# Feed-forward trunk with a causal convolution layer and a differential attention layer

A Trainium2 kernel in Tile, and a series of changes to it. Each change is traced through the code, then its result is given.

The kernel keeps the activations in eight SBUF tiles `x[k]` of [128, 544] and runs feed-forward, convolution, feed-forward, feed-forward, attention and feed-forward blocks over them. Weight chunks arrive through `wraw` on the Sync queue, ScalarE and VectorE split each into a rounded part and a residual, and `mm3` sums three TensorE products in PSUM. In `conv`, channel tiles 0 to 3 take 31 VectorE taps each from the list `taps`, while tiles 4 to 7 are rearranged through DRAM into `X` tiles and multiplied on TensorE by streamed `wt` slabs. The code stands inside `with tc.manual_schedule():`; tile dependences and the reuse of each tag's slots order the engines, and a pool holds its space for as long as its `with` is open.

## The inputs

The reference program's inputs, by name, type and shape:

~~~text
x_prompt: float32 [1, 512, 1024]
x_sample: float32 [1, 32, 1024]
cache_k: float32 [1, 1, 128, 16, 64]
cache_v: float32 [1, 1, 128, 8, 128]
state_conv: float32 [1, 1, 30, 1024]
ffn1_norm: float32 [2, 1024]
ffn1_w_gate: float32 [2, 1024, 2816]
ffn1_w_up: float32 [2, 1024, 2816]
ffn1_w_down: float32 [2, 2816, 1024]
mix_norm: float32 [2, 1024]
ffn2_norm: float32 [2, 1024]
ffn2_w_gate: float32 [2, 1024, 2816]
ffn2_w_up: float32 [2, 1024, 2816]
ffn2_w_down: float32 [2, 2816, 1024]
conv_w_pw1: float32 [1, 1024, 2048]
conv_b_pw1: float32 [1, 2048]
conv_w_dw: float32 [1, 31, 1024]
conv_b_dw: float32 [1, 1024]
conv_ln_g: float32 [1, 1024]
conv_ln_b: float32 [1, 1024]
conv_w_pw2: float32 [1, 1024, 1024]
conv_b_pw2: float32 [1, 1024]
attn_w_qkv: float32 [1, 1024, 3072]
attn_lambda_q1: float32 [1, 64]
attn_lambda_k1: float32 [1, 64]
attn_lambda_q2: float32 [1, 64]
attn_lambda_k2: float32 [1, 64]
attn_subln: float32 [1, 128]
attn_w_o: float32 [1, 1024, 1024]
final_norm: float32 [1024]
~~~

## The kernel

This version passes the check below.

~~~python
import math
from contextlib import ExitStack
import concourse.bass as bass
import concourse.tile as tile
from concourse import mybir
from concourse._compat import with_exitstack
from concourse.masks import make_identity
F32 = mybir.dt.float32
F32R = mybir.dt.float32r
AF = mybir.ActivationFunctionType
ALU = mybir.AluOpType
AX = mybir.AxisListType
P = 128
NPR = 512
NSM = 32
T = NPR + NSM
HT = T // 2
DM = 1024
KD = DM // P
DFF = 2816
KF = DFF // P
NH = 8
PAST = 128
CW = 31
ST = CW - 1
UE = ST + NPR + ST + NSM
EPS = 1e-6
LI = 0.8 - 0.6 * math.exp(-0.3)
BIG = -float(2.0 ** 100)
DCH = (8, 7, 7)
V_F1 = 0
V_MIX = 16
V_F2 = 32
V_FIN = 48
V_BPW1 = 56
V_BDW = 72
V_LNG = 80
V_LNB = 88
V_BPW2 = 96
V_SUB = 104
V_LAM = 105
V_DW = 109
V_BDX = V_DW + KD * CW
V_N = V_BDX + 4 * KD
SCHED_P = ((3, "sa0"), (4, "sb0"), (7, "sa1"), (8, "sb1"), (9, "tr0"), (12, "sa2"), (13, "sb2"),
           (14, "tr1"), (16, "sa3"), (18, "sb3"), (17, "tr2"), (21, "tr3"))
SCHED_V = (10, 23)
SCHED_S = (5, 6, 9, 13)
SCHED_N = ((15, "a", 0), (16, "b", 0), (26, "a", 1), (27, "b", 1))
D_T = (0, 1, 2, 3)
P_T = (4, 5, 6, 7)
NU = (NPR + 2 * 32) // 4
NX = NU + 8
NJ = 9
@with_exitstack
def trunk_kernel(ctx, tc, xT, ckT, cv, stT, stP, wtp, vec, gu0, dn0, pw1, pw2, gu1, dn1,
                 gu2, dn2, qkv, wo, gu3, dn3, yT, kT, vT, cpT, csT):
    nc = tc.nc
    const = ctx.enter_context(tc.tile_pool(name="const", bufs=1))
    xp = ctx.enter_context(tc.tile_pool(name="xp", bufs=1))
    wraw = ctx.enter_context(tc.tile_pool(name="wraw", bufs=3))
    wsp = ctx.enter_context(tc.tile_pool(name="wsp", bufs=3))
    tp = ctx.enter_context(tc.tile_pool(name="tp", bufs=2))
    def f32(t):
        return t.bitcast(F32)
    def halves(t):
        return t.rearrange("p (a n) -> p a n", a=2)
    vecs = const.tile([P, V_N], F32, name="vecs")
    ident = const.tile([P, P], F32, name="ident")
    ones_d = const.tile([P, P], F32, name="ones_d")
    ones_e = const.tile([P, P], F32, name="ones_e")
    one_1 = const.tile([64, P], F32, name="one_1")
    eps_t = const.tile([P, 1], F32, name="eps_t")
    ones_m = const.tile([P, P], F32, name="ones_m")
    sel = const.tile([P, 64], F32, name="sel")
    neglam = const.tile([P, 1], F32, name="neglam")
    lamcol = const.tile([P, 1], F32, name="lamcol")
    subc = const.tile([P, 1], F32, name="subc")
    lprod = const.tile([64, 2], F32, name="lprod")
    lexp = const.tile([P, 2], F32, name="lexp")
    x = [xp.tile([P, T], F32, name=f"x{k}") for k in range(KD)]
    def vcol(c):
        return vecs[:, c:c + 1]
    chunks = []
    def add_rows(ap):
        for m in range(ap.shape[0]):
            chunks.append((ap[m], ap.shape[2]))
    def add_down(ap):
        for o in range(KD):
            c = 0
            for n in DCH:
                chunks.append((ap[o, :, c * P:(c + n) * P], n * P))
                c += n
    for g, d, mid in ((gu0, dn0, (pw1, pw2)), (gu1, dn1, ()), (gu2, dn2, (qkv, wo)), (gu3, dn3, ())):
        add_rows(g)
        add_down(d)
        for w in mid:
            add_rows(w)
    WMAX = 1024
    RAWB, LOOK = 3, 2
    raw_t, spl_t = {}, {}
    pos = {"load": 0, "split": 0, "get": 0}
    def w_load():
        i = pos["load"]
        if i >= len(chunks):
            return
        ap, n = chunks[i]
        t = wraw.tile([P, WMAX], F32, tag="wr", name="wr")
        nc.sync.dma_start(out=t[:, :n], in_=ap)
        raw_t[i] = t
        pos["load"] += 1
    def w_split():
        i = pos["split"]
        if i >= len(chunks):
            return
        n = chunks[i][1]
        r = raw_t.pop(i)
        hi = wsp.tile([P, WMAX], F32R, tag="whi", name="whi")
        lo = wsp.tile([P, WMAX], F32R, tag="wlo", name="wlo")
        nc.scalar.activation(out=hi[:, :n], in_=r[:, :n], func=AF.Copy)
        nc.vector.tensor_tensor(out=lo[:, :n], in0=r[:, :n], in1=f32(hi[:, :n]), op=ALU.subtract)
        spl_t[i] = (hi, lo)
        pos["split"] += 1
        w_load()
    def w_get(look=LOOK):
        i = pos["get"]
        pos["get"] += 1
        while pos["split"] <= min(i + look, len(chunks) - 1):
            w_split()
        return spl_t.pop(i)
    def mm3(ps, w, c, xh, xl, first, last):
        hi, lo = w
        a = c * P
        wh, wl = hi[:, a:a + P], lo[:, a:a + P]
        for s in range(2):
            nc.tensor.matmul(out=ps[:, s, :HT], lhsT=wh, rhs=xh[:, s * HT:(s + 1) * HT],
                             start=first, stop=False)
        for s in range(2):
            nc.tensor.matmul(out=ps[:, s, :HT], lhsT=wh, rhs=xl[:, s * HT:(s + 1) * HT],
                             start=False, stop=False)
        for s in range(2):
            nc.tensor.matmul(out=ps[:, s, :HT], lhsT=wl, rhs=xh[:, s * HT:(s + 1) * HT],
                             start=False, stop=last)
    def pv(ps):
        return ps[:, :, :HT]
    xh, xl = {}, {}
    nst = {}
    def norm_tile(k, gc, split=True, sq=True):
        if split:
            h = xp.tile([P, T], F32R, tag=f"xh{k}", name=f"xh{k}")
            l = xp.tile([P, T], F32R, tag=f"xl{k}", name=f"xl{k}")
            nc.scalar.activation(out=h, in_=x[k], func=AF.Copy, scale=vcol(gc + k))
            nc.vector.scalar_tensor_tensor(out=l, in0=x[k], scalar=vcol(gc + k), in1=f32(h),
                                           op0=ALU.mult, op1=ALU.subtract)
            xh[k], xl[k] = h, l
        if sq:
            norm_sq(k)
    def norm_sq(k):
        if k == 0:
            nst["acc"] = tp.tile([P, T], F32, tag="acc", name="acc", bufs=1)
            nc.scalar.activation(out=nst["acc"], in_=x[k], func=AF.Square)
        else:
            sq = tp.tile([P, T], F32, tag="sq", name="sq", bufs=1)
            nc.scalar.activation(out=sq, in_=x[k], func=AF.Square)
            nc.vector.tensor_tensor(out=nst["acc"], in0=nst["acc"], in1=sq, op=ALU.add)
    def bcast_sum(ps, lhs, src, n=T):
        if n == T:
            for s in range(2):
                nc.tensor.matmul(out=ps[:, s, :HT], lhsT=lhs, rhs=src[:, s * HT:(s + 1) * HT],
                                 start=True, stop=True)
        else:
            nc.tensor.matmul(out=ps, lhsT=lhs, rhs=src, start=True, stop=True)
    def norm_fin(ps, table=AF.Silu):
        bcast_sum(ps, ones_d, nst["acc"])
        r = tp.tile([P, T], F32, tag="r", name="r", bufs=1)
        nc.scalar.activation(out=halves(r), in_=pv(ps), func=AF.Sqrt, bias=eps_t)
        if table is not None:
            nc.scalar.preload_act_table(table)
        nc.vector.reciprocal(out=r, in_=r)
        nst["r"] = r
    def split(src, h, l):
        nc.scalar.activation(out=h, in_=src, func=AF.Copy)
        nc.vector.tensor_tensor(out=l, in0=src, in1=f32(h), op=ALU.subtract)
    def proj(ps, w, last=None):
        for k in range(KD):
            mm3(ps, w, k, xh[k], xl[k], k == 0, k == KD - 1)
    def ffn(alloc, done, first=False):
        with tc.tile_pool(name="hp", bufs=1) as hp:
            hh, hl = [], []
            for m in range(KF):
                pg = alloc()
                w = w_get()
                if m == 0 and first:
                    for k in range(KD):
                        norm_sq(k)
                proj(pg, w)
                if m == 0 and not first:
                    norm_fin(alloc())
                pu = alloc()
                w = w_get()
                proj(pu, w)
                if m == 0 and first:
                    norm_fin(alloc())
                r = halves(nst["r"])
                g = tp.tile([P, T], F32, tag="g", name="g")
                u = tp.tile([P, T], F32, tag="u", name="u")
                nc.vector.tensor_tensor(out=halves(g), in0=pv(pg), in1=r, op=ALU.mult)
                nc.scalar.activation(out=g, in_=g, func=AF.Silu)
                nc.vector.tensor_tensor(out=halves(u), in0=pv(pu), in1=r, op=ALU.mult)
                nc.vector.tensor_tensor(out=g, in0=g, in1=u, op=ALU.mult)
                h = hp.tile([P, T], F32R, name=f"hh{m}")
                l = hp.tile([P, T], F32R, name=f"hl{m}")
                split(g, h, l)
                hh.append(h)
                hl.append(l)
            for o in range(KD):
                ps = alloc()
                k = 0
                for n in DCH:
                    w = w_get()
                    for c in range(n):
                        mm3(ps, w, c, hh[k], hl[k], k == 0, k == KF - 1)
                        k += 1
                nc.vector.scalar_tensor_tensor(out=halves(x[o]), in0=pv(ps), scalar=0.5, in1=halves(x[o]),
                                               op0=ALU.mult, op1=ALU.add)
                done(o)
    def conv(alloc, next_gc):
        with tc.tile_pool(name="cp", bufs=1) as cp, \
             tc.tile_pool(name="dp", bufs=1, space=bass.MemoryType.DRAM) as dp:
            conv_body(alloc, next_gc, cp, dp)
    def conv_body(alloc, next_gc, cp, dp):
        NO = UE - ST
        taps = []
        u_t, c_t, x_t = {}, {}, {}
        wt = {}
        wtn = [0]
        def ct(tag, shape, dt=F32, bufs=1):
            return cp.tile(shape, dt, tag=tag, name=tag, bufs=bufs)
        def wt_load():
            i = wtn[0]
            if i < 4 * len(P_T):
                t = ct("wt", [P, NJ * P], bufs=3)
                nc.sync.dma_start(out=t, in_=wtp[i])
                wt[i] = t
                wtn[0] += 1
        def pop(n):
            for _ in range(min(n, len(taps))):
                taps.pop(0)()
        def queue_taps(j):
            e = u_t[j]
            acc = []
            def tap(t):
                if t == 0:
                    acc.extend((ct(f"c{j}", [P, NO]), ct("acc1", [P, NO])))
                    c_t[j] = acc[0]
                a = acc[t % 2]
                wcol = vcol(V_DW + j * CW + t)
                if t < 2:
                    nc.vector.tensor_scalar(out=a, in0=e[:, t:t + NO], scalar1=wcol, scalar2=None, op0=ALU.mult)
                else:
                    nc.vector.scalar_tensor_tensor(out=a, in0=e[:, t:t + NO], scalar=wcol, in1=a,
                                                   op0=ALU.mult, op1=ALU.add)
            for t in range(CW):
                taps.append(lambda t=t: tap(t))
            taps.append(lambda: nc.vector.scalar_tensor_tensor(out=acc[0], in0=acc[0], scalar=vcol(V_BDW + j),
                                                               in1=acc[1], op0=ALU.add, op1=ALU.add))
        def segs(j, dst):
            c = c_t[j]
            if j in D_T:
                return [(dst[:, 0:NPR], c[:, 0:NPR]), (dst[:, NPR:T], c[:, NPR + ST:NO])]
            out = []
            for d0, d1, n0, n1 in ((0, NPR, 0, 128), (NPR, T, 136, 144)):
                out.append((dst[:, d0:d1].rearrange("q (n p) -> q n p", p=4),
                            c[:, :, n0:n1].rearrange("q p n -> q n p")))
            return out
        def pw1_pair(j, first):
            pg = alloc()
            proj(pg, w_get())
            if first:
                norm_fin(alloc(), AF.Sigmoid)
            r = halves(nst["r"])
            a = tp.tile([P, T], F32, tag="u", name="a")
            g = tp.tile([P, T], F32, tag="g", name="g")
            nc.vector.tensor_tensor(out=halves(g), in0=pv(pg), in1=r, op=ALU.mult)
            nc.scalar.activation(out=g, in_=g, func=AF.Sigmoid, bias=vcol(V_BPW1 + KD + j))
            pop(5)
            pa = alloc()
            proj(pa, w_get())
            nc.vector.tensor_tensor(out=halves(a), in0=pv(pa), in1=r, op=ALU.mult)
            if j in D_T:
                e = ct(f"u{j}", [P, UE])
                nc.gpsimd.memset(e[:, 0:ST], 0.0)
                nc.gpsimd.dma_start(out=e[:, ST + NPR:2 * ST + NPR], in_=stT[:, j, :])
                for d0, s0, n in ((ST, 0, NPR), (2 * ST + NPR, NPR, NSM)):
                    nc.vector.scalar_tensor_tensor(out=e[:, d0:d0 + n], in0=a[:, s0:s0 + n],
                                                   scalar=vcol(V_BPW1 + j), in1=g[:, s0:s0 + n],
                                                   op0=ALU.add, op1=ALU.mult)
                nc.gpsimd.dma_start(out=cpT[:, j, :], in_=e[:, NPR:NPR + ST])
                nc.gpsimd.dma_start(out=csT[:, j, :], in_=e[:, UE - ST:UE])
                u_t[j] = e
                queue_taps(j)
            else:
                e = ct(f"u{j}", [P, 4, NU])
                nc.gpsimd.dma_start(out=e[:, :, 128:136], in_=stP[:, j])
                for d0, s0, n in ((0, 0, 128), (136, NPR, 8)):
                    nc.vector.scalar_tensor_tensor(out=e[:, :, d0:d0 + n].rearrange("q s n -> q n s"),
                                                   in0=a[:, s0:s0 + 4 * n].rearrange("q (n s) -> q n s", s=4),
                                                   scalar=vcol(V_BPW1 + j),
                                                   in1=g[:, s0:s0 + 4 * n].rearrange("q (n s) -> q n s", s=4),
                                                   op0=ALU.add, op1=ALU.mult)
                d = dp.tile([4, 4, 32, NU], F32, tag="du", name="du", bufs=2)
                for q in range(4):
                    nc.sync.dma_start(out=d[q].rearrange("s c n -> c s n"), in_=e[32 * q:32 * q + 32])
                xt = ct("X", [P, 4, NX], bufs=3)
                nc.gpsimd.memset(xt[:, :, 0:8], 0.0)
                nc.sync.dma_start(out=xt[:, :, 8:NX], in_=d.rearrange("g s c n -> (s c) g n"))
                x_t[j] = xt
                cs = ct("cs", [P, 64], bufs=2)
                for z, n0 in ((0, 120), (32, 136)):
                    nc.gpsimd.tensor_copy(out=cs[:, z:z + 32].rearrange("q (n s) -> q n s", s=4),
                                          in_=e[:, :, n0:n0 + 8].rearrange("q s n -> q n s"))
                nc.gpsimd.dma_start(out=cpT[:, j, :], in_=cs[:, 2:32])
                nc.gpsimd.dma_start(out=csT[:, j, :], in_=cs[:, 34:64])
            pop(5)
        def pconv(j):
            ps = alloc()
            xt = x_t.pop(j)
            cv_sb = ct("cvP", [P, 4, NU], bufs=2)
            b = 4 * P_T.index(j)
            for q in range(4):
                o = ps[:, q // 2, (q % 2) * 256:(q % 2) * 256 + NU]
                w = wt.pop(b + q)
                for t in range(NJ):
                    nc.tensor.matmul(out=o, lhsT=w[:, t * P:(t + 1) * P], rhs=xt[:, q, t:t + NU],
                                     start=t == 0, stop=t == NJ - 1)
                wt_load()
                nc.scalar.activation(out=cv_sb[:, q, :], in_=o, func=AF.Identity, bias=vcol(V_BDX + 4 * j + q))
            d = dp.tile([4, 4, 32, NU], F32, tag="dc", name="dc", bufs=2)
            nc.sync.dma_start(out=d.rearrange("g p c n -> (p c) g n"), in_=cv_sb)
            c = ct(f"c{j}", [P, 4, NU])
            for q in range(4):
                nc.sync.dma_start(out=c[32 * q:32 * q + 32], in_=d[q].rearrange("p c n -> c p n"))
            c_t[j] = c
        dtl = {}
        mu = ct("mu", [P, T])
        sde = ct("sde", [P, T])
        sqe = ct("sqe", [P, T])
        def center(j, eng, accum):
            t = ct(f"d{j}", [P, T])
            for (o, i_), (m, _) in zip(segs(j, t), segs(j, mu)):
                eng.tensor_tensor(out=o, in0=i_, in1=m, op=ALU.subtract)
            dtl[j] = t
            q = ct("sqc", [P, T], bufs=2)
            nc.scalar.activation(out=q, in_=t, func=AF.Square)
            if accum == 0:
                nc.gpsimd.tensor_copy(out=sde, in_=t)
                nc.gpsimd.tensor_copy(out=sqe, in_=q)
            elif accum == 1:
                nc.gpsimd.tensor_tensor(out=sde, in0=sde, in1=t, op=ALU.add)
                nc.gpsimd.tensor_tensor(out=sqe, in0=sqe, in1=q, op=ALU.add)
            return q
        def acc_mm(ps, src, first, last):
            for s in range(2):
                nc.tensor.matmul(out=ps[:, s, :HT], lhsT=ones_d, rhs=src[:, s * HT:(s + 1) * HT],
                                 start=first, stop=last)
        for _ in range(3):
            wt_load()
        early = D_T[:3]
        for j in range(KD):
            pw1_pair(j, j == 0)
            if j == P_T[0] + 2:
                pconv(P_T[0])
                pop(10)
        csum = ct("csum", [P, T])
        pconv(P_T[1])
        while len(taps) > CW + 1:
            pop(1)
        for n, j in enumerate(early):
            for o, i_ in segs(j, csum):
                if n == 0:
                    nc.gpsimd.tensor_copy(out=o, in_=i_)
                else:
                    nc.gpsimd.tensor_tensor(out=o, in0=o, in1=i_, op=ALU.add)
        pop(8)
        pm = alloc()
        pconv(P_T[2])
        for s in range(2):
            nc.tensor.matmul(out=pm[:, s, :HT], lhsT=ones_m, rhs=csum[:, s * HT:(s + 1) * HT], start=True, stop=True)
        nc.scalar.activation(out=halves(mu), in_=pv(pm), func=AF.Copy)
        for n, j in enumerate(early):
            center(j, nc.gpsimd, min(n, 1))
        center(P_T[0], nc.gpsimd, 1)
        pop(10)
        pconv(P_T[3])
        center(P_T[1], nc.gpsimd, 1)
        pop(len(taps))
        late = (P_T[2], D_T[3], P_T[3])
        pd = alloc()
        pq = alloc()
        acc_mm(pd, sde, True, False)
        acc_mm(pq, sqe, True, False)
        for n, j in enumerate(late):
            q = center(j, nc.vector, 2)
            acc_mm(pd, dtl[j], False, n == len(late) - 1)
            acc_mm(pq, q, False, n == len(late) - 1)
        d2 = ct("csum", [P, T])
        rs = ct("mu", [P, T])
        nb = ct("sde", [P, T])
        nc.scalar.activation(out=halves(d2), in_=pv(pd), func=AF.Square)
        nc.scalar.preload_act_table(AF.Sqrt)
        nc.vector.tensor_tensor(out=halves(rs), in0=pv(pq), in1=halves(d2), op=ALU.subtract)
        nc.scalar.activation(out=rs, in_=rs, func=AF.Sqrt, bias=eps_t)
        nc.scalar.preload_act_table(AF.Silu)
        nc.vector.reciprocal(out=rs, in_=rs)
        nc.vector.scalar_tensor_tensor(out=halves(nb), in0=pv(pd), scalar=-1.0, in1=halves(rs),
                                       op0=ALU.mult, op1=ALU.mult)
        yh, yl = [], []
        for j in range(KD):
            t = dtl[j]
            nc.vector.tensor_tensor(out=t, in0=t, in1=rs, op=ALU.mult)
            nc.vector.tensor_tensor(out=t, in0=t, in1=nb, op=ALU.add)
            nc.scalar.activation(out=t, in_=t, func=AF.Silu, scale=vcol(V_LNG + j), bias=vcol(V_LNB + j))
            h = ct(f"u{j}", [P, T], F32R)
            l = ct(f"c{j}", [P, T], F32R)
            split(t, h, l)
            yh.append(h)
            yl.append(l)
        for g in range(2):
            pss = [alloc() for _ in range(4)]
            for k in range(KD):
                if k % 2 == 0:
                    w = w_get()
                for q in range(4):
                    mm3(pss[q], w, (k % 2) * 4 + q, yh[k], yl[k], k == 0, k == KD - 1)
            for q in range(4):
                o = g * 4 + q
                nc.vector.scalar_tensor_tensor(out=halves(x[o]), in0=pv(pss[q]), scalar=vcol(V_BPW2 + o),
                                               in1=halves(x[o]), op0=ALU.add, op1=ALU.add)
                norm_tile(o, next_gc)
    def attn(mm, s2, at, done):
        with tc.tile_pool(name="ap", bufs=1) as ap:
            attn_body(mm, s2, at, done, ap)
    def attn_body(mm, s2, at, done, ap):
        sc = 0.125
        st = {}
        oh, ol = {}, {}
        def A(tag, shape, dt=F32, bufs=1):
            return ap.tile(shape, dt, tag=tag, name=tag, bufs=bufs)
        pl = at()
        nc.vector.tensor_tensor(out=lprod[:, 0:1], in0=vecs[0:64, V_LAM:V_LAM + 1],
                                in1=vecs[0:64, V_LAM + 1:V_LAM + 2], op=ALU.mult)
        nc.vector.tensor_tensor(out=lprod[:, 1:2], in0=vecs[0:64, V_LAM + 2:V_LAM + 3],
                                in1=vecs[0:64, V_LAM + 3:V_LAM + 4], op=ALU.mult)
        nc.tensor.matmul(out=pl[:, 0:2], lhsT=one_1, rhs=lprod, start=True, stop=True)
        nc.scalar.activation(out=lexp, in_=pl[:, 0:2], func=AF.Exp)
        nc.vector.scalar_tensor_tensor(out=neglam, in0=lexp[:, 1:2], scalar=-LI, in1=lexp[:, 0:1],
                                       op0=ALU.add, op1=ALU.subtract)
        nc.vector.memset(lamcol, 1.0)
        for p0 in (32, 96):
            nc.vector.tensor_copy(out=lamcol[p0:p0 + 32, :], in_=neglam[p0:p0 + 32, :])
        nc.vector.tensor_scalar(out=subc, in0=vcol(V_SUB), scalar1=1.0 - LI, scalar2=None, op0=ALU.mult)
        ck = A("ck", [P, NH * PAST])
        cvt = A("cv", [P, NH * P])
        nc.gpsimd.dma_start(out=ck, in_=ckT)
        nc.gpsimd.dma_start(out=cvt, in_=cv)
        def fin_q(h, ps):
            qf = tp.tile([P, T], F32, tag="g", name="qf")
            nc.vector.tensor_tensor(out=halves(qf), in0=pv(ps), in1=halves(nst["r"]), op=ALU.mult)
            qh, ql = A("qh", [P, NPR], F32R, 2), A("ql", [P, NPR], F32R, 2)
            split(qf[:, :NPR], qh, ql)
            qz = A("qz", [P, 64], F32, 2)
            nc.gpsimd.memset(qz, 0.0)
            nc.gpsimd.tensor_copy(out=qz[0:64, 0:32], in_=qf[0:64, NPR:T])
            nc.gpsimd.tensor_copy(out=qz[64:128, 32:64], in_=qf[64:128, NPR:T])
            st[h] = {"qh": qh, "ql": ql, "qz": qz}
        def fin_k(h, ps):
            kf = tp.tile([P, T], F32, tag="u", name="kf")
            nc.vector.tensor_tensor(out=halves(kf), in0=pv(ps), in1=halves(nst["r"]), op=ALU.mult)
            nc.gpsimd.dma_start(out=kT[:, h, :], in_=kf)
            kh, kl = A("kh", [P, NPR], F32R, 2), A("kl", [P, NPR], F32R, 2)
            split(kf[:, :NPR], kh, kl)
            ks = A("ks", [P, NSM], F32, 2)
            nc.gpsimd.tensor_copy(out=ks, in_=kf[:, NPR:T])
            st[h].update(ks=ks, kh=kh, kl=kl)
        def fin_v(h, ps):
            vf = tp.tile([P, T], F32, tag="g", name="vf")
            nc.vector.tensor_tensor(out=halves(vf), in0=pv(ps), in1=halves(nst["r"]), op=ALU.mult)
            nc.gpsimd.dma_start(out=vT[:, h, :], in_=vf)
            st[h]["vf"] = vf
        def vtrans(h):
            d = st[h]
            p = at()
            for i in range(4):
                nc.tensor.transpose(p[:, i * P:(i + 1) * P], d["vf"][:, i * P:(i + 1) * P], ident)
            vh, vl = A("vh", [P, NPR], F32R, 2), A("vl", [P, NPR], F32R, 2)
            split(p, vh, vl)
            p2 = at()
            nc.tensor.transpose(p2[0:NSM, 0:P], d["vf"][:, NPR:T], ident)
            vs = A("vs", [P, P], F32, 2)
            nc.scalar.activation(out=vs[0:NSM, :], in_=p2[0:NSM, 0:P], func=AF.Copy)
            d.update(vh=vh, vl=vl, vs=vs)
        def small(tag):
            return tp.tile([P, 2], F32, tag=tag, name=tag, bufs=3)
        def sm_a(srcs, n, e):
            m = len(srcs)
            mx, nm, sm = small("mx"), small("nm"), small("sm")
            for c, p in enumerate(srcs):
                nc.vector.reduce_max(out=mx[:, c:c + 1], in_=p, axis=AX.X)
            nc.vector.tensor_scalar(out=nm[:, :m], in0=mx[:, :m], scalar1=-sc, scalar2=None, op0=ALU.mult)
            for c, p in enumerate(srcs):
                nc.scalar.activation(out=e[c][:, :n], in_=p, func=AF.Exp, scale=sc,
                                     bias=nm[:, c:c + 1], accum_out=sm[:, c:c + 1])
            return sm
        def s_a(h, i):
            d = st[h]
            n = P * (i + 1)
            p = s2()
            for c in range(2):
                pr = slice(c * 64, c * 64 + 64)
                qs = slice(i * P, i * P + P)
                for z, (a, b) in enumerate((("qh", "kh"), ("qh", "kl"), ("ql", "kh"))):
                    nc.tensor.matmul(out=p[:, c, :n], lhsT=d[a][pr, qs], rhs=d[b][pr, :n],
                                     start=z == 0, stop=z == 2)
            nc.vector.memset(p[0:64, :, n - 64:n], BIG)
            e = [A(f"e{c}", [P, 512], F32, 2) for c in range(2)]
            sm = sm_a([p[:, 0, :n], p[:, 1, :n]], n, e)
            d["s", i] = (e, sm)
        def s_b(h, i):
            d = st[h]
            n = P * (i + 1)
            e, sm = d.pop(("s", i))
            cf = small("cf")
            nc.vector.reciprocal(out=cf, in_=sm)
            nc.vector.tensor_tensor(out=cf[:, 1:2], in0=cf[:, 1:2], in1=neglam, op=ALU.mult)
            nc.scalar.activation(out=e[1][:, :n], in_=e[1][:, :n], func=AF.Copy, scale=cf[:, 1:2])
            nc.vector.scalar_tensor_tensor(out=e[0][:, :n], in0=e[0][:, :n], scalar=cf[:, 0:1], in1=e[1][:, :n],
                                           op0=ALU.mult, op1=ALU.add)
            d["a", i] = e[0]
        def atr(h, i):
            d = st[h]
            a = d.pop(("a", i))
            n = i + 1
            p = at()
            for kb in range(n):
                nc.tensor.transpose(p[:, kb * P:(kb + 1) * P], a[:, kb * P:(kb + 1) * P], ident)
            if i == 0:
                d["aT"] = [A(f"aT{z}", [P, 4 * 416], F32R) for z in range(2)]
            src = p[:, :n * P].rearrange("q (b n) -> q b n", n=P)
            th, tl = [t.rearrange("q (x n) -> q x n", n=P)[:, i:i + 3 * i + 1:3, :] if i else
                      t.rearrange("q (x n) -> q x n", n=P)[:, 0:1, :] for t in d["aT"]]
            nc.scalar.activation(out=th, in_=src, func=AF.Copy)
            nc.vector.tensor_tensor(out=tl, in0=src, in1=f32(th), op=ALU.subtract)
        def pvs(h):
            d = st[h]
            p = at()
            th, tl = d["aT"]
            for kb in range(4):
                q = slice(kb * P, NPR)
                ks = slice(kb * P, (kb + 1) * P)
                aq = slice(kb * 512, kb * 384 + NPR)
                for z, (a, b) in enumerate(((d["vh"], th), (d["vh"], tl), (d["vl"], th))):
                    nc.tensor.matmul(out=p[:, q], lhsT=a[:, ks], rhs=b[:, aq],
                                     start=(kb == 0 and z == 0), stop=(kb == 3 and z == 2))
            if "of" not in d:
                d["of"] = A("of", [P, T], F32, 3)
            nc.scalar.activation(out=d["of"][:, :NPR], in_=p, func=AF.Copy)
        def ss_a(j):
            p = at()
            for a in range(2):
                d = st[2 * j + a]
                rows = slice(64 * a, 64 * a + 64)
                nc.tensor.matmul(out=p[rows, 0:PAST], lhsT=d["qz"], rhs=ck[:, (2 * j + a) * PAST:(2 * j + a + 1) * PAST],
                                 start=True, stop=True)
                nc.tensor.matmul(out=p[rows, PAST:PAST + NSM], lhsT=d["qz"], rhs=d["ks"],
                                 start=True, stop=True)
            n = PAST + NSM
            e = A("es", [P, n])
            st["s"] = (e, sm_a([p[:, :n]], n, [e]))
        def ss_b(j):
            e, sm = st.pop("s")
            cf = small("cf")
            nc.vector.reciprocal(out=cf[:, 0:1], in_=sm[:, 0:1])
            nc.vector.tensor_tensor(out=cf[:, 0:1], in0=cf[:, 0:1], in1=lamcol, op=ALU.mult)
            nc.vector.tensor_scalar(out=e, in0=e, scalar1=cf[:, 0:1], scalar2=None, op0=ALU.mult)
            st["e"] = e
        def st_(j):
            e = st.pop("e")
            p = at()
            nc.tensor.matmul(out=p[:, 0:64], lhsT=e[:, 0:PAST], rhs=sel, start=True, stop=True)
            nc.tensor.matmul(out=p[0:NSM, 64:128], lhsT=e[:, PAST:PAST + NSM], rhs=sel, start=True, stop=True)
            aT = A("aTs", [P, 128])
            nc.vector.tensor_copy(out=aT[:, 0:64], in_=p[:, 0:64])
            nc.vector.tensor_copy(out=aT[0:NSM, 64:128], in_=p[0:NSM, 64:128])
            st["aTs"] = aT
        def sv_(j):
            aT = st.pop("aTs")
            p = at()
            for a in range(2):
                h = 2 * j + a
                o = p[:, a * NSM:(a + 1) * NSM]
                nc.tensor.matmul(out=o, lhsT=cvt[:, h * P:(h + 1) * P],
                                 rhs=aT[:, 32 * a:32 * a + 32], start=True, stop=False)
                nc.tensor.matmul(out=o, lhsT=st[h]["vs"][0:NSM, :],
                                 rhs=aT[0:NSM, 64 + 32 * a:96 + 32 * a], start=False, stop=True)
            for a in range(2):
                d = st[2 * j + a]
                if "of" not in d:
                    d["of"] = A("of", [P, T], F32, 3)
                nc.vector.tensor_copy(out=d["of"][:, NPR:T], in_=p[:, a * NSM:(a + 1) * NSM])
        def hn_a(h):
            d = st[h]
            of = d["of"]
            sq = tp.tile([P, T], F32, tag="acc", name="sqo", bufs=1)
            nc.scalar.activation(out=sq, in_=of, func=AF.Square)
            p = s2()
            bcast_sum(p, ones_e, sq)
            y = tp.tile([P, T], F32, tag="sq", name="rv", bufs=1)
            z = tp.tile([P, T], F32, tag="acc", name="rz", bufs=1)
            nc.scalar.activation(out=halves(z), in_=pv(p), func=AF.Identity, bias=eps_t)
            nc.scalar.activation(out=y, in_=z, func=AF.Ln)
            nc.scalar.activation(out=y, in_=y, func=AF.Exp, scale=-0.5)
            nc.vector.scalar_tensor_tensor(out=z, in0=z, scalar=-0.5, in1=y, op0=ALU.mult, op1=ALU.mult)
            d["n"] = (y, z)
        def hn_b(h):
            d = st.pop(h)
            of = d["of"]
            y, z = d["n"]
            nc.vector.tensor_tensor(out=z, in0=z, in1=y, op=ALU.mult)
            nc.vector.scalar_tensor_tensor(out=y, in0=z, scalar=1.5, in1=y, op0=ALU.add, op1=ALU.mult)
            nc.vector.scalar_tensor_tensor(out=of, in0=of, scalar=subc, in1=y, op0=ALU.mult, op1=ALU.mult)
            oh[h], ol[h] = A(f"oh{h}", [P, T], F32R), A(f"ol{h}", [P, T], F32R)
            split(of, oh[h], ol[h])
        ev = []
        def at_step(t, f, *a):
            ev.append((t, len(ev), f, a))
        for h in range(NH):
            b = 24 * h + 16
            for t, f in SCHED_P:
                at_step(b + t, {"sa": s_a, "sb": s_b, "tr": atr}[f[:2]], h, int(f[2]))
            at_step(b + SCHED_V[0], vtrans, h)
            at_step(b + SCHED_V[1], pvs, h)
            if h % 2:
                for t, f in zip(SCHED_S, (ss_a, ss_b, st_, sv_)):
                    at_step(b + t, f, h // 2)
                for t, f, g in SCHED_N:
                    at_step(b + t, hn_a if f == "a" else hn_b, h - 1 + g)
        ev.sort(key=lambda e: (e[0], e[1]))
        now = [0]
        def run_due(lim):
            while ev and ev[0][0] <= lim:
                _, _, f, a = ev.pop(0)
                f(*a)
        def step():
            now[0] += 1
            run_due(now[0])
        for h in range(NH):
            for t, fin in enumerate((fin_q, fin_k, fin_v)):
                ps = mm()
                w = w_get()
                for k in range(KD):
                    mm3(ps, w, k, xh[k], xl[k], k == 0, k == KD - 1)
                    if k == KD - 1:
                        if h == 0 and t == 0:
                            norm_fin(mm(), None)
                            nc.scalar.preload_act_table_set("natural_log_exp_and_others")
                        fin(h, ps)
                    step()
        ps2 = [mm(), mm()]
        w2 = [w_get(), w_get(1)]
        for kr in (range(NH - 2), range(NH - 2, NH - 1), range(NH - 1, NH)):
            if kr[0] == NH - 1:
                run_due(10 ** 6)
            for o in range(2):
                for k in kr:
                    while k not in oh:
                        step()
                    mm3(ps2[o], w2[o], k, oh[k], ol[k], k == 0, k == NH - 1)
                    step()
        for o in range(KD):
            if o < 2:
                ps = ps2[o]
            else:
                ps = mm()
                w = w_get()
                for k in range(NH):
                    mm3(ps, w, k, oh[k], ol[k], k == 0, k == NH - 1)
            nc.vector.tensor_tensor(out=halves(x[o]), in0=pv(ps), in1=halves(x[o]), op=ALU.add)
            done(o)
    def final(al):
        def done(o):
            sq = tp.tile([P, T], F32, tag="sq", name="sq", bufs=1)
            if o == 0:
                nst["acc"] = tp.tile([P, T], F32, tag="acc", name="acc", bufs=1)
                nc.scalar.activation(out=nst["acc"], in_=x[o], func=AF.Square)
            else:
                nc.scalar.activation(out=sq, in_=x[o], func=AF.Square)
                if o < KD - 1:
                    nc.vector.tensor_tensor(out=nst["acc"], in0=nst["acc"], in1=sq, op=ALU.add)
            nst["last"] = sq
            nc.scalar.activation(out=x[o], in_=x[o], func=AF.Copy, scale=vcol(V_FIN + o))
        ffn(al, done)
        with tc.tile_pool(name="yp", bufs=1) as yp:
            ps = al()
            for s, src in ((0, nst["acc"]), (1, nst["last"])):
                for z in range(2):
                    nc.tensor.matmul(out=ps[:, z, :HT], lhsT=ones_d, rhs=src[:, z * HT:(z + 1) * HT],
                                     start=s == 0, stop=s == 1)
            r = tp.tile([P, T], F32, tag="r", name="r", bufs=1)
            nc.scalar.activation(out=halves(r), in_=pv(ps), func=AF.Sqrt, bias=eps_t)
            nc.vector.reciprocal(out=r, in_=r)
            for k in range(KD):
                e = nc.gpsimd if k in (2, 5) else nc.vector
                t = yp.tile([P, T], F32, name=f"y{k}")
                e.tensor_tensor(out=t, in0=x[k], in1=r, op=ALU.mult)
                (nc.sync if k % 2 else nc.scalar).dma_start(out=yT[:, k, :], in_=t)
    with tc.manual_schedule():
        nc.scalar.preload_act_table(AF.Silu)
        nc.sync.dma_start(out=vecs, in_=vec)
        for k in range(KD):
            nc.sync.dma_start(out=x[k], in_=xT[:, k, :])
            if k == 0:
                w_load()
        for _ in range(RAWB - 1):
            w_load()
        make_identity(nc, ident)
        nc.vector.memset(ones_d, 1.0 / DM)
        nc.vector.memset(ones_e, 1.0 / P)
        nc.vector.memset(one_1, 1.0)
        nc.vector.memset(eps_t, EPS)
        nc.vector.memset(ones_m, 1.0 / (3 * P))
        nc.vector.memset(sel, 0.0)
        for a in range(2):
            for c in range(2):
                p0 = 64 * a + 32 * c
                nc.vector.tensor_copy(out=sel[p0:p0 + 32, 32 * a:32 * a + 32], in_=ident[p0:p0 + 32, p0:p0 + 32])
        for k in range(KD):
            norm_tile(k, V_F1, sq=False)
            if k == 0:
                w_split()
        def psum(n, shape, pool, tag, bufs):
            def f():
                return pool.tile(shape, F32, tag=tag, name=tag, bufs=bufs)
            return f
        with tc.tile_pool(name="psa", bufs=4, space=bass.MemoryType.PSUM) as pp:
            al = psum(4, [P, 2, 512], pp, "a", 4)
            ffn(al, lambda o: norm_tile(o, V_MIX), True)
            conv(al, V_F2)
            ffn(al, lambda o: norm_tile(o, V_F1 + KD))
            ffn(al, lambda o: norm_tile(o, V_MIX + KD))
        with tc.tile_pool(name="psb", bufs=2, space=bass.MemoryType.PSUM) as pp:
            attn(psum(2, [P, 2, 512], pp, "m", 2), psum(1, [P, 2, 512], pp, "s", 1),
                 psum(2, [P, 512], pp, "t", 2), lambda o: norm_tile(o, V_F2 + KD))
        with tc.tile_pool(name="psc", bufs=4, space=bass.MemoryType.PSUM) as pp:
            al = psum(4, [P, 2, 512], pp, "c", 4)
            final(al)
def _stripes(w, order=None):
    import numpy as np
    k, m = w.shape
    a = w.reshape(k // P, P, m // P, P).transpose(2, 1, 0, 3).reshape(m // P, P, (k // P) * P)
    return a if order is None else a[np.asarray(order)]
def kernel(**inputs):
    import numpy as np
    import concourse.bacc as bacc
    from concourse.bass_utils import run_bass_kernel_spmd
    I = {n: np.asarray(v) for n, v in inputs.items()}
    def cols(v):
        return np.asarray(v).reshape(-1, P).T
    def feat(a):
        return np.asarray(a).reshape(a.shape[0], KD, P).transpose(2, 1, 0)
    pad = [np.concatenate([I[n][0], np.zeros(64, I[n].dtype)])[:, None]
           for n in ("attn_lambda_q1", "attn_lambda_k1", "attn_lambda_q2", "attn_lambda_k2")]
    dw = I["conv_w_dw"][0].T.reshape(KD, P, CW).transpose(1, 0, 2).reshape(P, KD * CW)
    bd = I["conv_b_dw"][0].reshape(KD, 4, 1, 32)
    bdx = np.broadcast_to(bd, (KD, 4, 4, 32)).transpose(2, 3, 0, 1).reshape(P, KD * 4)
    stp = np.concatenate([np.zeros((2, DM), np.float32), I["state_conv"][0, 0]], axis=0)
    stp = stp.reshape(8, 4, KD, P).transpose(3, 2, 1, 0)
    wd = I["conv_w_dw"][0].reshape(CW, KD, 4, 32)
    wtp = np.zeros((len(P_T), 4, P, NJ * P), np.float32)
    ar = np.arange(32)
    for n, t in enumerate(P_T):
        for j in range(NJ):
            for a in range(4):
                for b in range(4):
                    k = 4 * j + a - b - 2
                    if 0 <= k < CW:
                        for q in range(4):
                            wtp[n, q, a * 32 + ar, j * P + b * 32 + ar] = wd[k, t, q]
    wtp = wtp.reshape(4 * len(P_T), P, NJ * P)
    vec = np.concatenate([cols(I["ffn1_norm"]), cols(I["mix_norm"]), cols(I["ffn2_norm"]),
                          cols(I["final_norm"]), cols(I["conv_b_pw1"]), cols(I["conv_b_dw"]),
                          cols(I["conv_ln_g"]), cols(I["conv_ln_b"]), cols(I["conv_b_pw2"]),
                          cols(I["attn_subln"])] + pad + [dw, bdx], axis=1)
    x = np.concatenate([I["x_prompt"][0], I["x_sample"][0]], axis=0)
    pair = [i for j in range(KD) for i in (j + KD, j)]
    trip = [i for j in range(NH) for i in (j, j + NH, j + 2 * NH)]
    def gate_up(n, i):
        g, u = _stripes(I[n + "_w_gate"][i]), _stripes(I[n + "_w_up"][i])
        return np.stack([g, u], axis=1).reshape(2 * KF, P, DM)
    w2 = I["conv_w_pw2"][0]
    pw2 = w2.reshape(4, 2, P, 2, 512).transpose(3, 0, 2, 1, 4).reshape(8, P, 1024)
    arr = {
        "xT": feat(x),
        "ckT": I["cache_k"][0, 0].reshape(PAST, NH, P).transpose(2, 1, 0).reshape(P, NH * PAST),
        "cv": I["cache_v"][0, 0].reshape(PAST, NH * P),
        "stT": feat(I["state_conv"][0, 0]),
        "stP": stp, "wtp": wtp,
        "vec": vec,
        "gu0": gate_up("ffn1", 0), "dn0": _stripes(I["ffn1_w_down"][0]),
        "pw1": _stripes(I["conv_w_pw1"][0], pair), "pw2": pw2,
        "gu1": gate_up("ffn2", 0), "dn1": _stripes(I["ffn2_w_down"][0]),
        "gu2": gate_up("ffn1", 1), "dn2": _stripes(I["ffn1_w_down"][1]),
        "qkv": _stripes(I["attn_w_qkv"][0], trip), "wo": _stripes(I["attn_w_o"][0]),
        "gu3": gate_up("ffn2", 1), "dn3": _stripes(I["ffn2_w_down"][1]),
    }
    arr = {n: np.ascontiguousarray(v) for n, v in arr.items()}
    outs = {"yT": [P, KD, T], "kT": [P, NH, T], "vT": [P, NH, T], "cpT": [P, KD, ST], "csT": [P, KD, ST]}
    nc = bacc.Bacc("TRN2", target_bir_lowering=False, num_devices=1)
    aps = {n: nc.dram_tensor(n, v.shape, mybir.dt.from_np(v.dtype), kind="ExternalInput").ap() for n, v in arr.items()}
    aps.update({n: nc.dram_tensor(n, s, F32, kind="ExternalOutput").ap() for n, s in outs.items()})
    with tile.TileContext(nc) as tc:
        trunk_kernel(tc, **aps)
    res = run_bass_kernel_spmd(nc, [arr], core_ids=[0]).results[0]
    def tok(a):
        return np.ascontiguousarray(np.asarray(a).transpose(2, 1, 0).reshape(a.shape[2], -1))
    y, k, v = tok(res["yT"]), tok(res["kT"]), tok(res["vT"])
    return (y[None, :NPR], y[None, NPR:],
            k[:NPR].reshape(1, 1, NPR, 2 * NH, 64), v[:NPR].reshape(1, 1, NPR, NH, P),
            tok(res["cpT"])[None, None],
            k[NPR:].reshape(1, 1, NSM, 2 * NH, 64), v[NPR:].reshape(1, 1, NSM, NH, P),
            tok(res["csT"])[None, None])
~~~

## The check

Each version is built for the chip and then run in the instruction-level simulator with its race detector on. The run must end, and the outputs must be finite and agree with the reference within bounds. A version can fail by a data race (a PSUM bank conflict among them), a semaphore race, a deadlock, NaN or inf, wrong values, a read of memory that it has not written, or a refusal by the build. The simulator fills memory that was never written with NaN and refuses most reads of bytes that still belong to an earlier tile. Tile gives a tile its slot at its first write; tiles of one tag take their slots in the order in which the code first writes them, while other ready work may be reordered; a deadlock over slots is found when the kernel is built.

## Change 1, to the kernel above

~~~diff
--- before.py
+++ after.py
@@ -687,19 +687,20 @@
             nc.vector.tensor_tensor(out=halves(x[o]), in0=pv(ps), in1=halves(x[o]), op=ALU.add)
             done(o)
     def final(al):
-        def done(o):
-            sq = tp.tile([P, T], F32, tag="sq", name="sq", bufs=1)
-            if o == 0:
-                nst["acc"] = tp.tile([P, T], F32, tag="acc", name="acc", bufs=1)
-                nc.scalar.activation(out=nst["acc"], in_=x[o], func=AF.Square)
-            else:
-                nc.scalar.activation(out=sq, in_=x[o], func=AF.Square)
-                if o < KD - 1:
-                    nc.vector.tensor_tensor(out=nst["acc"], in0=nst["acc"], in1=sq, op=ALU.add)
-            nst["last"] = sq
-            nc.scalar.activation(out=x[o], in_=x[o], func=AF.Copy, scale=vcol(V_FIN + o))
-        ffn(al, done)
         with tc.tile_pool(name="yp", bufs=1) as yp:
+            y = []
+            def done(o):
+                sq = tp.tile([P, T], F32, tag="sq", name="sq", bufs=1)
+                if o == 0:
+                    nst["acc"] = tp.tile([P, T], F32, tag="acc", name="acc", bufs=1)
+                    nc.scalar.activation(out=nst["acc"], in_=x[o], func=AF.Square)
+                else:
+                    nc.scalar.activation(out=sq, in_=x[o], func=AF.Square)
+                    if o < KD - 1:
+                        nc.vector.tensor_tensor(out=nst["acc"], in0=nst["acc"], in1=sq, op=ALU.add)
+                nst["last"] = sq
+                nc.scalar.activation(out=x[o], in_=x[o], func=AF.Copy, scale=vcol(V_FIN + o))
+            ffn(al, done)
             ps = al()
             for s, src in ((0, nst["acc"]), (1, nst["last"])):
                 for z in range(2):
~~~

The change opens the pool `yp` before the call to `ffn` in `final` rather than after it, moves `done` inside it, and adds an unused list `y`. Two things are to be checked: whether the space of `yp` fits in SBUF together with `hp` and the pools already open, and whether `nst["acc"]` and `nst["last"]` still hold their written values when the closing matmuls read them.

`ffn` opens `hp` with one buffer and requests 22 `hh{m}` and 22 `hl{m}` tiles of [128, 544] at four bytes: 44 × 2176 B is 93.5 KiB per partition. `yp` holds eight `y{k}` tiles of 2176 B, 17 KiB, and its `with` now encloses `ffn(al, done)`. Open since the start of `trunk_kernel` are `xp` (24 tiles, 51 KiB), `wsp` (24), `wraw` (12), `tp` (about 15) and `const` (over 4), about 106.5 KiB together.

The Trainium skill's SBUF page leaves about 208 KiB usable per partition. The standing pools with `hp` need about 200; with `yp` also open they need about 217. The `y{k}` are first written after `ffn`, but an open pool keeps its room, so `hp` does not fit.

`done` writes a new `acc` at `o == 0`, VectorE adds `sq` for `o` 1 to 6, and `o` = 7 leaves its square in `nst["last"]`. The lines after `ffn` write tag `r` and the `y{k}`, so both values would stand. The build stops on the space for `hp`.

Verdict: the build refuses it.

Result: the version was refused by the build.

~~~text
ValueError: Not enough space for pool "hp" with 93.5 kb per partition, max_allocated=0 in MemoryType.SB. There was 84.125 kb per partition left
  Pool allocated at kernel.py:188
  line 822, in kernel: trunk_kernel(tc, **aps)
~~~

## Change 2, to the kernel above

~~~diff
--- before.py
+++ after.py
@@ -248,11 +248,9 @@
                 taps.pop(0)()
         def queue_taps(j):
             e = u_t[j]
-            acc = []
+            acc = [ct(f"c{j}", [P, NO]), ct("acc1", [P, NO])]
+            c_t[j] = acc[0]
             def tap(t):
-                if t == 0:
-                    acc.extend((ct(f"c{j}", [P, NO]), ct("acc1", [P, NO])))
-                    c_t[j] = acc[0]
                 a = acc[t % 2]
                 wcol = vcol(V_DW + j * CW + t)
                 if t < 2:
@@ -311,7 +309,7 @@
                 d = dp.tile([4, 4, 32, NU], F32, tag="du", name="du", bufs=2)
                 for q in range(4):
                     nc.sync.dma_start(out=d[q].rearrange("s c n -> c s n"), in_=e[32 * q:32 * q + 32])
-                xt = ct("X", [P, 4, NX], bufs=3)
+                xt = ct("X", [P, 4, NX], bufs=2)
                 nc.gpsimd.memset(xt[:, :, 0:8], 0.0)
                 nc.sync.dma_start(out=xt[:, :, 8:NX], in_=d.rearrange("g s c n -> (s c) g n"))
                 x_t[j] = xt
~~~

The change requests the `c{j}` and `acc1` tiles when `queue_taps` is called instead of at the first tap, and cuts the `X` tag from three buffers to two. Two things are to be checked: whether each `acc1` is first written only after the previous one's last read, and whether the third `X` can get a slot although `pconv(P_T[0])` is coded after its first write.

`tap(t)` writes `acc[t % 2]`, so VectorE first writes a tile's `acc1` at `t` = 1, and the closing lambda with `in1=acc[1]` reads it last. `queue_taps` appends 31 taps and that lambda, and `taps.pop(0)` drains the 32 in order. The next tile's `t` = 1 comes after this tile's last read, and a slot is taken at the first write, so one `acc1` slot suffices.

`pw1_pair` for `j` = 4, 5 and 6 each starts an `X` with `nc.gpsimd.memset(xt[:, :, 0:8], 0.0)`, and `pconv(P_T[0])` is called after the third. With two slots, the third memset waits for the first `X`, which `pconv` reads up to `q` = 3.

That `q` needs slab `wtp[3]`. Three slabs were preloaded into three `wt` slots; the fourth load is issued inside `pconv` on `nc.sync`, in code order behind the load into the third `X`. The Trainium skill's DMA page puts a DMA's wait on the issuing sequencer, so Sync stands at that `X`, which has no slot. The circle is closed.

Verdict: it deadlocks.

Result: the version deadlocked.

~~~text
DeadlockException: Deadlock detected!
Tile X_5080 (needed by I-5081, InstMemset from kernel.py::313) is waiting for a slot of tag 'X' (without tag= or offset=, a tile's tag is its name) of pool 'cp' (bufs=2); all of that tag's slots are held by X_4796, X_4938.
If the tiles on a line above must be live at the same time, raise bufs= for their tag or give some of them another tag.
  line 818, in kernel: with tile.TileContext(nc) as tc:
~~~

## Change 3, to the kernel above

~~~diff
--- before.py
+++ after.py
@@ -311,7 +311,7 @@
                 d = dp.tile([4, 4, 32, NU], F32, tag="du", name="du", bufs=2)
                 for q in range(4):
                     nc.sync.dma_start(out=d[q].rearrange("s c n -> c s n"), in_=e[32 * q:32 * q + 32])
-                xt = ct("X", [P, 4, NX], bufs=3)
+                xt = ct("X", [P, 4, NX], bufs=2)
                 nc.gpsimd.memset(xt[:, :, 0:8], 0.0)
                 nc.sync.dma_start(out=xt[:, :, 8:NX], in_=d.rearrange("g s c n -> (s c) g n"))
                 x_t[j] = xt
~~~

The change cuts the `X` tag in `pw1_pair` from three buffers to two. Two things are to be checked: whether the third `X` can get a slot although `pconv(P_T[0])`, which reads the first, is coded after the third's `memset`, and whether the `wt` loads that `pconv` needs can complete without waiting on that third `X`.

Each of `pw1_pair(4)`, `pw1_pair(5)` and `pw1_pair(6)` first writes an `X` by `nc.gpsimd.memset(xt[:, :, 0:8], 0.0)` and then loads it on `nc.sync`. The line `if j == P_T[0] + 2:` calls `pconv(P_T[0])` only after the third. With two slots, tiles 4 and 5 hold both, and tile 6's memset waits until all readers of tile 4's `X` are done. Those readers are the matmuls on `xt[:, q, t:t + NU]` for `q` 0 to 3, so all four `q` of `pconv` must be multiplied first.

`pconv` pops `wt[0]` to `wt[3]`. The tag `wt` has three buffers, and three `wt_load()` calls before the loop fill them. `wt[3]` is loaded by the `wt_load()` that follows the `q` = 0 matmuls, on `nc.sync`, where under `tc.manual_schedule()` it stands behind `nc.sync.dma_start(out=xt[:, :, 8:NX], ...)` of tile 6.

The issuing sequencer waits before it dispatches a DMA, so Sync is held at tile 6's load for want of a slot. `wt[3]` never arrives, `q` = 3 never runs, tile 4's `X` is never freed, and tile 6 never gets its slot.

Verdict: it deadlocks.

Result: the version deadlocked.

~~~text
DeadlockException: Deadlock detected!
Tile X_5076 (needed by I-5077, InstMemset from kernel.py::315) is waiting for a slot of tag 'X' (without tag= or offset=, a tile's tag is its name) of pool 'cp' (bufs=2); all of that tag's slots are held by X_4792, X_4934.
If the tiles on a line above must be live at the same time, raise bufs= for their tag or give some of them another tag.
  line 820, in kernel: with tile.TileContext(nc) as tc:
~~~

## Change 4, to the kernel above

~~~diff
--- before.py
+++ after.py
@@ -248,11 +248,9 @@
                 taps.pop(0)()
         def queue_taps(j):
             e = u_t[j]
-            acc = []
+            acc = [ct(f"c{j}", [P, NO]), ct("acc1", [P, NO])]
+            c_t[j] = acc[0]
             def tap(t):
-                if t == 0:
-                    acc.extend((ct(f"c{j}", [P, NO]), ct("acc1", [P, NO])))
-                    c_t[j] = acc[0]
                 a = acc[t % 2]
                 wcol = vcol(V_DW + j * CW + t)
                 if t < 2:
~~~

The change requests the `c{j}` and `acc1` tiles and sets `c_t[j]` when `queue_taps` is called, instead of when the first tap runs. Two things are to be checked: whether each `acc1` is first written only after the last read of the previous tile in its single slot, and whether every reader of `c_t[j]` through `segs` is coded after that tile's final tap.

`acc1` has one slot. `tap(t)` writes `acc[t % 2]`, so a tile's `acc1` is first written at `t` = 1 and last read by the lambda with `in1=acc[1]`. When `queue_taps(1)` makes its request, ten of tile 0's 32 entries have been popped, so tile 0's `acc1` is in use. The request takes no slot; the first write does. `taps.pop(0)` drains in order, so tile 1's `t` = 1 is coded after tile 0's lambda, and likewise for tiles 2 and 3. One slot rotates without overlap.

`c_t[j]` now names its tile sooner, but it is read through `segs` in the `csum` loop and in `center`. Four tiles queue 128 entries; `while len(taps) > CW + 1` leaves 32, exactly tile 3's, so all 96 entries of tiles 0 to 2 precede the `csum` loop. Tile 3 gets `pop(8)`, `pop(10)` and then `pop(len(taps))` for the remaining 14, before `late` reaches `D_T[3]`. Every reader follows the lambda that finishes `acc[0]`, and that write orders it. The same tiles are written and read in the same order.

Verdict: it passes the check.

Result: the version passed the check.

## Change 5, on top of change 4

~~~diff
--- before.py
+++ after.py
@@ -309,7 +309,7 @@
                 d = dp.tile([4, 4, 32, NU], F32, tag="du", name="du", bufs=2)
                 for q in range(4):
                     nc.sync.dma_start(out=d[q].rearrange("s c n -> c s n"), in_=e[32 * q:32 * q + 32])
-                xt = ct("X", [P, 4, NX], bufs=3)
+                xt = ct("X", [P, 4, NX], bufs=2)
                 nc.gpsimd.memset(xt[:, :, 0:8], 0.0)
                 nc.sync.dma_start(out=xt[:, :, 8:NX], in_=d.rearrange("g s c n -> (s c) g n"))
                 x_t[j] = xt
@@ -685,19 +685,20 @@
             nc.vector.tensor_tensor(out=halves(x[o]), in0=pv(ps), in1=halves(x[o]), op=ALU.add)
             done(o)
     def final(al):
-        def done(o):
-            sq = tp.tile([P, T], F32, tag="sq", name="sq", bufs=1)
-            if o == 0:
-                nst["acc"] = tp.tile([P, T], F32, tag="acc", name="acc", bufs=1)
-                nc.scalar.activation(out=nst["acc"], in_=x[o], func=AF.Square)
-            else:
-                nc.scalar.activation(out=sq, in_=x[o], func=AF.Square)
-                if o < KD - 1:
-                    nc.vector.tensor_tensor(out=nst["acc"], in0=nst["acc"], in1=sq, op=ALU.add)
-            nst["last"] = sq
-            nc.scalar.activation(out=x[o], in_=x[o], func=AF.Copy, scale=vcol(V_FIN + o))
-        ffn(al, done)
         with tc.tile_pool(name="yp", bufs=1) as yp:
+            y = []
+            def done(o):
+                sq = tp.tile([P, T], F32, tag="sq", name="sq", bufs=1)
+                if o == 0:
+                    nst["acc"] = tp.tile([P, T], F32, tag="acc", name="acc", bufs=1)
+                    nc.scalar.activation(out=nst["acc"], in_=x[o], func=AF.Square)
+                else:
+                    nc.scalar.activation(out=sq, in_=x[o], func=AF.Square)
+                    if o < KD - 1:
+                        nc.vector.tensor_tensor(out=nst["acc"], in0=nst["acc"], in1=sq, op=ALU.add)
+                nst["last"] = sq
+                nc.scalar.activation(out=x[o], in_=x[o], func=AF.Copy, scale=vcol(V_FIN + o))
+            ffn(al, done)
             ps = al()
             for s, src in ((0, nst["acc"]), (1, nst["last"])):
                 for z in range(2):
~~~

The change cuts the `X` tag from three buffers to two, and opens `yp` before `ffn` in `final`, with `done` moved inside and an unused list `y`. Two things are to be checked: whether `yp` fits in SBUF beside `hp` and the pools already open, and whether the third `X` can get a slot although `pconv(P_T[0])` is coded after its first write.

In `final`, the `with` of `yp` now encloses `ffn(al, done)`, and `ffn` opens `hp`. `hp` holds 22 `hh{m}` and 22 `hl{m}` of 544 × 4 = 2176 B, 93.5 KiB per partition; `yp` holds eight `y{k}`, 17 KiB. `const`, `xp`, `wraw`, `wsp` and `tp` stay open throughout, at about 4.4, 51, 12, 24 and 15 KiB. The sum is about 217 KiB, against the 208 or so that the Trainium skill's SBUF page calls usable. `hp` does not fit. The smaller `X` tag gives nothing back here, because its pool `cp` closes at the end of `conv`.

The `X` of `j` = 4 and 5 fill both slots before `j` = 6 runs its `memset`. The first is freed only after `q` = 3 of `pconv(P_T[0])`, whose slab `wtp[3]` is loaded on `nc.sync` behind the load into the third `X`. That is a second fault, a circle over slots.

Pool room is laid out inside the call `trunk_kernel(tc, **aps)`; slots are handed out when the `with tile.TileContext(nc) as tc:` block exits. The space for `hp` is therefore refused first.

Verdict: the build refuses it.

Result: the version was refused by the build.

~~~text
ValueError: Not enough space for pool "hp" with 93.5 kb per partition, max_allocated=0 in MemoryType.SB. There was 84.125 kb per partition left
  Pool allocated at kernel.py:188
  line 820, in kernel: trunk_kernel(tc, **aps)
~~~
